# A change to a kernel

A Trainium2 kernel in raw Bass. Each change is traced through the code before it is run; then its result is given, and at the end why.

## The inputs

From the reference program:

~~~python
D_MODEL = 1024
BATCH = 1
SEQ = 512
DEPTH = 1
HGRN_HEADS = 4
HGRN_HEAD_DIM = 128
HGRN_WIDTH = HGRN_HEADS * HGRN_HEAD_DIM
HGRN_CHUNK = 64
FOX_HEADS = 8
FOX_HEAD_DIM = 64
FOX_WIDTH = FOX_HEADS * FOX_HEAD_DIM
FOX_QBLOCK = 128
PEER_HEADS = 8
PEER_DK = 256
PEER_DK_HALF = PEER_DK // 2
N_KEYS = 128
N_EXPERTS = N_KEYS * N_KEYS
PEER_TOPK = 16
PEER_CHUNK = 128
RMS_EPS = 1e-6
_IN_SIZES = (HGRN_WIDTH, HGRN_WIDTH, HGRN_WIDTH, HGRN_WIDTH,
             FOX_WIDTH, FOX_WIDTH, FOX_WIDTH, FOX_HEADS,
             D_MODEL, D_MODEL)
IN_WIDTH = sum(_IN_SIZES)
IN_SPLITS = tuple(int(v) for v in np.cumsum(_IN_SIZES)[:-1])
kernel_name = "hgrn2_fox_gated_peer_block"
_drawn_inputs = setup_inputs
def setup_inputs(seed: int = 0) -> dict:
    key = jax.random.key(seed)
    ks = jax.random.split(key, 16)
    f32 = jnp.float32
    nrm = lambda k, shape, s: jax.random.normal(k, shape, f32) * s
    return {
        "x": nrm(ks[0], (BATCH, SEQ, D_MODEL), 1.0),
        "norm_mix_w": 1.0 + nrm(ks[1], (DEPTH, D_MODEL), 0.02),
        "w_in": nrm(ks[2], (DEPTH, D_MODEL, IN_WIDTH), D_MODEL ** -0.5),
        "hgrn_lb_logits": nrm(ks[3], (DEPTH + 1, HGRN_WIDTH), 0.5),
        "hgrn_norm_w": 1.0 + nrm(ks[4], (DEPTH, HGRN_WIDTH), 0.02),
        "fox_f_bias": 2.0 + nrm(ks[5], (DEPTH, FOX_HEADS), 0.5),
        "w_branch_hgrn": nrm(ks[6], (DEPTH, HGRN_WIDTH, D_MODEL), HGRN_WIDTH ** -0.5),
        "w_branch_fox": nrm(ks[7], (DEPTH, FOX_WIDTH, D_MODEL), FOX_WIDTH ** -0.5),
        "w_out": nrm(ks[8], (DEPTH, D_MODEL, D_MODEL), D_MODEL ** -0.5),
        "norm_ffn_w": 1.0 + nrm(ks[9], (DEPTH, D_MODEL), 0.02),
        "peer_w_q": nrm(ks[10], (DEPTH, D_MODEL, PEER_HEADS * PEER_DK), D_MODEL ** -0.5),
        "peer_sub_keys": nrm(ks[11], (DEPTH, PEER_HEADS, 2, N_KEYS, PEER_DK_HALF), PEER_DK_HALF ** -0.5),
        "peer_u": nrm(ks[12], (DEPTH, N_EXPERTS, D_MODEL), D_MODEL ** -0.5),
        "peer_v": nrm(ks[13], (DEPTH, N_EXPERTS, D_MODEL), 0.5),
        "norm_final_w": 1.0 + nrm(ks[14], (D_MODEL,), 0.02),
    }
def setup_inputs(seed=0):
    import zlib
    import numpy as np
    out = dict(_drawn_inputs(seed))
    spreads = {}
    factors = {'hgrn_norm_w': 3.012, 'norm_final_w': 2.874}
    for name, (base, spread) in spreads.items():
        noise = np.random.default_rng([zlib.crc32(name.encode()), seed]).standard_normal(out[name].shape)
        drawn = base * np.exp(spread * noise) if base else spread * noise
        out[name] = __import__('jax').numpy.asarray(drawn.astype(out[name].dtype))
    for name, factor in factors.items():
        out[name] = (out[name] * factor).astype(out[name].dtype)
    return out
~~~

## The kernel

This version passes the check below. Parts that the changes do not touch are left out, as marked.

~~~python
import concourse.bass as bass
from concourse import mybir
from contextlib import ExitStack
F32 = mybir.dt.float32
F32R = mybir.dt.float32r
BF16 = mybir.dt.bfloat16
U32 = mybir.dt.uint32
ALU = mybir.AluOpType
ACT = mybir.ActivationFunctionType
AX = mybir.AxisListType
P = 128
D = 1024
T = 512
KD = D // P
NT = T // P
HH, HF = 4, 8
DHF = 64
FR = 64 + HF
PH = 8
NK = 128
NC = NK
TOPK = 16
EPS = 1e-6
W = KD * P
LOWEST = -3.0e38
RAW, SPL, RING = 4, 8, 4
LEAD = 4
LOAD_LEAD = 7
COL_HF = [512 + P * i for i in range(4)]
COL_HQ = [P * i for i in range(4)]
COL_HI = [1024 + P * i for i in range(4)]
COL_FV = [3072 + P * i for i in range(4)]
COL_FF = [None]
COL_FQ = [2048 + P * i for i in range(4)]
COL_FK = [2560 + P * i for i in range(4)]
COL_GATES = [3592 + P * i for i in range(16)]
COL_HG = [1536 + P * i for i in range(4)]
COLS = COL_HF + COL_HQ + COL_HI + COL_FV + COL_FF + COL_FQ + COL_FK + COL_GATES[:12] + COL_HG + COL_GATES[12:]
N_IN = len(COLS)
# ... lines 40 to 43 left out
NQ = PH * 2
U0 = WQ0 + NQ
V0 = U0 + NC
N_UNITS = V0 + NC
LEVELS = 7
EV_DIAG, EV_OFFX, EV_OFFY, EV_OUT, EV = 7, 8, 9, 10, 11
HG_STEP0 = 10
FX_STEP0 = 32
ON_STEP = [HG_STEP0 + (EV * (h + 1) - 1) // 2 for h in range(HH)]
ROOT_STEP = 34
ROW_STEP = [35, 36, 38, 39]
FIRST = 6
PAIRS_FX = HF // 2
SCORES_STEP = [FX_STEP0] + [FX_STEP0 + 3 * p - 1 for p in range(1, PAIRS_FX)]
BLOCKS = [(0, 3), (0, 2), (0, 0), (1, 3), (1, 2), (1, 0), (0, 1), (1, 1)]
BLOCK_MAX = [1, 3, 3, 4, 6, 6, 7, 8]
P_AT = {3: 0, 2: 512, 0: 896, 1: 1024}
PT_AT = {0: 0, 1: 512, 3: 896, 2: 1024}
TB = 32
QUAD = 4
TS = 3
DT = T - P
S0 = TS * P
TILES = [3, 0, 1, 2]
SLOTS = PH * TOPK
ROWS = 6
NQUAD = DT // QUAD
HOTS = 4
PAIRS = 3
AWS = 3
def exp_events(e):
    return (e // EV) * 8 + min(e % EV, 7) + (1 if e % EV > EV_OFFX else 0)
def gate_no(n):
    if GA0 <= n < HG0:
        return n - GA0
    return n - GA0 - 4 if HG0 + 4 <= n < N_IN else None
def hgrn_slots(n):
    lo = 2 * (n - HG_STEP0)
    return [e for e in (lo, lo + 1) if 0 <= e < EV * HH]
def exp_slot(e):
    return ((e // EV) * LEVELS + e % EV) % 3
def spl_slot(n):
    return n % SPL if n < U0 else n % RING
def spl_before(n):
    return max([m for m in range(max(0, n - SPL), n) if spl_slot(m) == spl_slot(n)], default=None)
def build(nc, xT, w_in, w_ff, c_head, norm_mix, lb_logits, hgrn_norm, fox_bias, w_a, w_b, w_out, norm_ffn, w_q, keys,
          u_t, u_rows, v_tab, norm_final, c_f32, c_mask, c_iota, yT):
    gates_d = nc.dram_tensor("gates_raw", (16, P, T), F32, kind="Internal").ap()
    scores_d = nc.dram_tensor("key_scores", (NT, P, NQ, NK), F32, kind="Internal").ap()
    gelu_d = nc.dram_tensor("gelu_ux", (NC, P, DT), F32, kind="Internal").ap()
    dense_d = nc.dram_tensor("dense_gates", (DT // TB, P, NC * TB), F32, kind="Internal").ap()
    outer = ExitStack()
    def sb(ctx, name, shape, dt=F32):
        return ctx.enter_context(nc.sbuf_tensor(name, shape, dt))
    def sem(name):
        return outer.enter_context(nc.semaphore(name))
    with outer:
        raw = sb(outer, "raw", [P, RAW, W])
        spl_a = sb(outer, "spl_a", [P, 2, RING, W], F32R)
        act = sb(outer, "act", [P, 2, KD, T], F32R)
        ab = sb(outer, "ab", [P, KD, T])
        cst = sb(outer, "cst", [P, 3, P])
        nrm = sb(outer, "nrm", [P, 4, KD])
        ident, ones = cst[:, 0, :], cst[:, 2, :]
        bank = [outer.enter_context(nc.psum_tensor(f"bank{i}", [P, T], F32)) for i in range(6)]
        x_rows = outer.enter_context(nc.psum_tensor("x_rows", [P, 2, T], F32))
        bank += [x_rows[:, 0, :], x_rows[:, 1, :]]
        first_half = ExitStack()
        spl_b = sb(first_half, "spl_b", [P, 2, SPL - RING, W], F32R)
        def spl(n, part, cols):
            s = spl_slot(n)
            return spl_a[:, part, s, cols] if s < RING else spl_b[:, part, s - RING, cols]
        unit_loaded = [sem(f"unit_loaded{i}") for i in range(RAW)]
        ab_hi, ab_lo = sem("ab_hi"), sem("ab_lo")
        hi_done, lo_done, unit_used = sem("hi_done"), sem("lo_done"), sem("unit_used")
# ... lines 119 to 134 left out
        def load_unit(sp, n):
            if n >= RAW:
                sp.wait_ge(lo_done, n - RAW + 1)
            s = n % RAW
            if BR0 <= n < WO0:
                c = (n - BR0) * P
                dst = raw[:, s, :].rearrange("p (k c) -> p k c", k=KD)
                sp.dma_start(dst[:, 0:4, :], w_a[:, c:c + P].rearrange("(k p) c -> p k c", p=P)) \
                    .then_inc(unit_loaded[s], 16)
                sp.dma_start(dst[:, 4:8, :], w_b[:, c:c + P].rearrange("(k p) c -> p k c", p=P)) \
                    .then_inc(unit_loaded[s], 16)
            elif n < U0:
                sp.dma_start(raw[:, s, :].rearrange("p (k c) -> p k c", k=KD), unit_source(n)) \
                    .then_inc(unit_loaded[s], 16)
            else:
                sp.dma_start(raw[:, s, :], unit_source(n)).then_inc(unit_loaded[s], 16)
        def loads_before(n, s):
            return sum(2 if BR0 <= m < WO0 else 1 for m in range(s, n + 1, RAW))
        def last_step(n):
            return n | 3 if HI0 <= n < FF0 else n
        def split_hi(eng, n):
            s = n % RAW
            eng.wait_ge(unit_loaded[s], 16 * loads_before(n, s))
            if spl_before(n) is not None:
                eng.wait_ge(unit_used, last_step(spl_before(n)) + 1)
            eng.activation(spl(n, 0, slice(0, W)), raw[:, s, :], ACT.Copy).then_inc(hi_done, 1)
        def split_lo(eng, n):
            eng.wait_ge(hi_done, n + 1)
            eng.tensor_tensor(spl(n, 1, slice(0, W)), raw[:, n % RAW, :],
                              spl(n, 0, slice(0, W)).bitcast(F32), ALU.subtract).then_inc(lo_done, 1)
        def passes(out, w_hi, w_lo, x_hi, x_lo, first, last):
            nc.tensor.matmul(out, w_hi, x_hi, start=first, stop=False)
            nc.tensor.matmul(out, w_hi, x_lo, start=False, stop=False)
            return nc.tensor.matmul(out, w_lo, x_hi, start=False, stop=last)
# ... lines 169 to 176 left out
        ctx = ExitStack()
        with ctx:
# ... lines 179 to 230 left out
            def pbank(n):
                return bank[n] if n < FIRST else bank[n % 2]
            def level_view(buf, h_size):
                return buf.rearrange("p (b u x) -> p b u x", u=2, x=h_size)
            def sync_mixers(sp):
# ... lines 236 to 241 left out
                load_unit(sp, 1)
                sp.dma_start(cst[:, :, :], c_f32).then_inc(consts_in, 16)
                sp.dma_start(lbt[:, 0:2, :], lb_logits).then_inc(small_in, 16)
                sp.dma_start(nrm[:, 1, :], norm_ffn).then_inc(small_in, 16)
                sp.dma_start(nrm[:, 2, :], norm_final).then_inc(small_in, 16)
                sp.dma_start(hnw[:, :], hgrn_norm).then_inc(small_in, 16)
                sp.dma_start(fbias[:, :], fox_bias).then_inc(small_in, 16)
                load_unit(sp, 2)
                load_unit(sp, 3)
                sp.dma_start(probs[:, 0:8 * P], c_mask).then_inc(mask_in, 16)
                sp.dma_start(probs_t[0:FR, 0:HF * P], c_head).then_inc(mask_in, 16)
                for n in range(4, LOAD_LEAD):
# ... lines 254 to 278 left out
                def link(ins):
                    steps[0] += 1
                    ins.then_inc(pchain, 1)
                    pool.wait_ge(pchain, steps[0])
# ... lines 283 to 310 left out
            def fox_probs(a, i):
                return [probs, probs_b][a][:, P_AT[i]:P_AT[i] + (i + 1) * P]
# ... lines 313 to 431 left out
            def vector_mixers(dve):
                steps = [0]
                def link(ins):
                    steps[0] += 1
                    ins.then_inc(chain, 1)
                    dve.wait_ge(chain, steps[0])
# ... lines 438 to 448 left out
                dve.tensor_tensor(kc[:, 3, :], kc[:, 3, :], kc[:, 1, :], ALU.add)
                link(dve.tensor_tensor(kc[:, 7, :], kc[:, 7, :], kc[:, 5, :], ALU.add))
                dve.tensor_tensor(kc[:, 7, :], kc[:, 7, :], kc[:, 3, :], ALU.add).then_inc(sum_ready, 1)
                dve.wait_ge(small_in, 16 * 5)
                link(dve.tensor_tensor(lbt[:, 4, :], lbt[:, 0, :], lbt[:, 1, :], ALU.max))
                link(dve.tensor_tensor(lbt[:, 2, :], lbt[:, 0, :], lbt[:, 4, :], ALU.subtract))
                dve.tensor_tensor(lbt[:, 3, :], lbt[:, 1, :], lbt[:, 4, :], ALU.subtract).then_inc(lb_diff, 1)
# ... lines 456 to 534 left out
                def fox_out(p):
                    dve.wait_ge(fx_pv, p + 1)
                    dve.tensor_copy(ab[:, 4 + p, :], bank[7][:, :]).then_inc(fx_out, 1)
# ... lines 538 to 757 left out
        ctx = ExitStack()
# ... lines 759 to 790 left out
                def x_chunk(c):
                    sp.dma_start(xbuf[:, c % 2, :], xT[c * P:(c + 1) * P, :]).then_inc(xres_in[c % 2], 16)
# ... lines 793 to 815 left out
            def gpsimd_queries(pool):
                for n in range(BR0, U0):
                    split_lo(pool, n + LEAD)
# ... lines 819 to 923 left out
                def mean_square(c):
                    pe.wait_ge(h_sq, c + 1)
                    nc.tensor.matmul(bank[6][:, :], ones, sqb[:, c % 2, :], start=c == 0, stop=c == KD - 1) \
                        .then_inc(h_ms, 1)
# ... lines 928 to 967 left out
            def _(sp):
                sync_mixers(sp)
                sync_queries(sp)
            @block.gpsimd
            def _(pool):
                gpsimd_mixers(pool)
                gpsimd_queries(pool)
            @block.scalar
            def _(act_e):
                scalar_mixers(act_e)
                scalar_queries(act_e)
            @block.vector
            def _(dve):
                vector_mixers(dve)
                vector_queries(dve)
            @block.tensor
            def _(pe):
                tensor_mixers(pe)
                tensor_queries(pe)
# ... lines 987 to 989 left out
        gates_in = mixbuf[:, 0:8 * DT].rearrange("p (s b c t) -> p s b c t", s=2, c=4, t=TB)
        gelu_in = mixbuf[:, 8 * DT:16 * DT].rearrange("p (s c t) -> p s c t", s=2, c=4)
        rows = sb(outer, "rows", [P, ROWS, D])
        expert = sb(outer, "expert", [P, SLOTS], U32)
        z_row = sb(outer, "z_row", [P, SLOTS])
        g_row = sb(outer, "g_row", [P, SLOTS])
        a_row = sb(outer, "a_row", [P, SLOTS])
# ... lines 997 to 1001 left out
        row_used = sem("row_used")
        z_gelu, a_ready = sem("z_gelu"), sem("a_ready")
        def mix_gates(sp, part_no):
            half = part_no % 2
            sp.dma_start(gates_in[:, half, :, :, :].rearrange("p b c t -> p b (c t)"),
                         dense_d[:, :, part_no * (4 * TB):(part_no + 1) * (4 * TB)].rearrange("b p x -> p b x")) \
                .then_inc(mix_in[half], 16)
        def mix_gelu(sp, part_no):
            half = part_no % 2
            for s in range(4):
                sp.wait_ge(gelu_stored[s], 16 * (part_no + 1))
            sp.dma_start(gelu_in[:, half, :, :],
                         gelu_d[part_no * 4:part_no * 4 + 4, :, :].rearrange("c p t -> p c t")) \
                .then_inc(mix_in[half], 16)
        def gather(pool, g):
            if g < SLOTS:
                pool.wait_ge(expert_ready, g // (2 * TOPK) + 1)
            if g >= ROWS:
                pool.wait_ge(row_used, g - ROWS + 1)
            s = g % SLOTS
            pool.indirect_dma_start(out=rows[:, g % ROWS, :], out_offset=None,
                                    in_=u_rows[:, :] if g < SLOTS else v_rows,
                                    in_offset=bass.IndirectOffsetOnAxis(ap=expert[:, s:s + 1], axis=0)) \
                .then_inc(row_in[g % ROWS], 16)
        def u_dot(dve, g, x):
            row = rows[:, g % ROWS, :]
            dve.wait_ge(row_in[g % ROWS], 16 * (g // ROWS + 1))
            dve.scalar_tensor_tensor(out=row, in0=row, scalar=1.0, in1=x, op0=ALU.mult, op1=ALU.mult,
                                     accum_out=z_row[:, g:g + 1]).then_inc(row_used, 1)
        ctx = ExitStack()
        with ctx:
            gl = sb(ctx, "gl", [P, 4, DT])
            fpair = gl[:, :, :].rearrange("p g t -> p (g t)").rearrange("p (i t) -> p i t", i=3)
            lists = sb(ctx, "lists", [P, 8 * NK])
            knock = lists[:, 0:4 * NK]
            cand = lists[:, 4 * NK:8 * NK].rearrange("p (h a b) -> p h a b", h=2, a=TOPK)
# ... lines 1038 to 1050 left out
            hot = sb(ctx, "hot", [P, HOTS, 2, QUAD, NK])
            hot_words = hot[:, :, :, :, :].rearrange("p q s t k -> p (q s t k)")
            acc = hot_words[:, 0:2 * D].rearrange("p (h d) -> p h d", h=2)
            fnb = hot_words[:, 2 * D:2 * D + 2 * T].rearrange("p (h t) -> p h t", h=2)
            fsq = raw[:, :, :].rearrange("p r w -> p (r w)").rearrange("p (k t) -> p k t", k=KD)
            aws = sb(ctx, "aws", [P, 2, AWS, DT], F32R)
            iota_in, iota_ready = sem("iota_in"), sem("iota_ready")
            sc_loaded = [sem(f"sc_loaded{i}") for i in range(PAIRS)]
            heads_read = sem("heads_read")
            z_free = sem("z_free")
# ... lines 1061 to 1064 left out
            quad_out = sem("quad_out")
            stage_stored = [sem("stage_stored0"), sem("stage_stored1")]
            def small(at):
                return bank[3][:, at:at + 4 * TOPK]
            iota = bank[3][:, 0:P]
            rank = small(P).bitcast(U32).rearrange("p (a s k) -> p a s k", a=2, s=2)
            key_f = small(P + 4 * TOPK).rearrange("p (a s k) -> p a s k", a=2, s=2)
            GATES_MIX_AT, GELU_MIX_AT = [119, 122], [120, 123]
            SCORES_AT = [0, 0, 0, 8, 14, 19, 24, 30, 35, 41, 46, 52, 58, 64, 70, 76]
            EXP_AT = [22, 45, 67, 89]
            SLOTS_AT = [None, 47, 70, 89]
            GATHER_AT = [6, 6, 6, 7, 8, 8, 10, 11, 13, 14, 15, 16, 17, 18, 20, 21, 22, 23, 24, 25, 26, 27, 28, 28,
# ... lines 1077 to 1082 left out
            PAIR_DOTS = [0, 2, 4, 4, 6, 6, 6, 6, 6, 4, 4, 4, 4, 4, 4, 4]
            PAIR_QUADS = [0, 0, 0, 0, 0, 0, 0, 0, 0, 8, 8, 8, 8, 8, 8, 8]
            PIECES = 8
            def quad_chunk(q):
                if q < 32:
                    return 51 + 22 * q // 32
                return 73 + 17 * (q - 32) // 32 if q < 64 else 91 + 3 * (q - 64) // 4
            a_mult, a_hi, a_lo = sem("a_mult"), sem("a_hi"), sem("a_lo")
            bank_final = sem("bank_final")
            f_h, f_sq, f_ms, f_mean, f_root, f_inv, f_out, stored = (
                sem("f_h"), sem("f_sq"), sem("f_ms"), sem("f_mean"), sem("f_root"), sem("f_inv"),
                sem("f_out"), sem("stored"))
            f_pair = sem("f_pair")
            ROW_STEPS = 122
            block = ctx.enter_context(nc.Block())
            @block.sync
            def _(sp):
                def scores(m):
                    if m >= PAIRS:
                        sp.wait_ge(heads_read, m - PAIRS + 1)
                    sp.dma_start(scb[:, m % PAIRS, :, :, :].rearrange("p h s k -> p (h s) k"),
                                 scores_d[TILES[m // 4], :, 4 * (m % 4):4 * (m % 4) + 4, :]) \
                        .then_inc(sc_loaded[m % PAIRS], 16)
                for s in range(2):
                    sp.wait_ge(sc_stored[s], 16 * (NQ // 2))
                scores(0)
                sp.dma_start(iota_f[:, :], c_iota).then_inc(iota_in, 16)
                for m in range(1, PAIRS):
                    scores(m)
                for j in range(2 * NC):
                    for m in range(PAIRS, 16):
                        if SCORES_AT[m] == j:
                            scores(m)
                    if j == GATES_MIX_AT[0]:
                        for half in range(2):
                            sp.wait_ge(stage_stored[half], 16 * (DT // TB // 2))
                    for part_no in range(2):
                        if GATES_MIX_AT[part_no] == j:
                            mix_gates(sp, part_no)
                        if GELU_MIX_AT[part_no] == j:
                            mix_gelu(sp, part_no)
                    if U0 + LOAD_LEAD + j < N_UNITS:
                        load_unit(sp, U0 + LOAD_LEAD + j)
                    part_no = (j - NC) // 4 + 2
                    if j >= NC and j % 4 == 2 and part_no < NC // 4:
                        sp.wait_ge(a_mult, 4 * (part_no - 2) + 4)
                        mix_gates(sp, part_no)
                        mix_gelu(sp, part_no)
                for c in range(KD):
                    sp.wait_ge(f_out, c + 1)
                    sp.dma_start(yT[c * P:(c + 1) * P, :], ab[:, c, :]).then_inc(stored, 16)
                sp.wait_ge(stored, 16 * KD)
            @block.gpsimd
            def _(pool):
                for j in range(NC):
                    split_lo(pool, U0 + LEAD + j)
                    for g in range(len(GATHER_AT)):
                        if GATHER_AT[g] == j:
                            gather(pool, g)
                for g in range(len(GATHER_AT), 2 * SLOTS):
                    gather(pool, g)
                for i in range(3):
                    pool.wait_ge(f_sq, 2 * i + 2)
                    pool.tensor_tensor(fpair[:, i, :], fsq[:, 2 * i, :], fsq[:, 2 * i + 1, :], ALU.add) \
                        .then_inc(f_pair, 1)
            @block.scalar
            def _(act_e):
                def weight_hi(j):
                    act_e.wait_ge(a_mult, j + 1)
                    if j >= AWS:
                        act_e.wait_ge(unit_used, V0 + j - AWS + 1)
                    act_e.activation(aws[:, 0, j % AWS, :], aw[:, j % 2, :], ACT.Copy).then_inc(a_hi, 1)
                act_e.wait_ge(iota_in, 16)
                act_e.activation(iota, iota_f[:, :], ACT.Copy).then_inc(iota_ready, 1)
                for j in range(NC):
                    n = U0 + j
                    split_hi(act_e, n + LEAD)
                    for i in range(NT):
                        if EXP_AT[i] == j:
                            act_e.wait_ge(tk_shift, i + 1)
                            act_e.activation(slot[:, i % 2, 2, :, :], slot[:, i % 2, 2, :, :], ACT.Exp) \
                                .then_inc(tk_exp, 1)
                    act_e.wait_ge(unit_used, n + 1)
                    if j >= 4:
                        act_e.wait_ge(gelu_stored[j % 4], 16 * (j // 4))
                    act_e.activation(gl[:, j % 4, :], bank[j % 2][:, 0:DT], ACT.Gelu).then_inc(z_free, 1)
                    for q in range(NQUAD):
                        if quad_chunk(q) != j:
                            continue
                        b, at = divmod(q * QUAD, TB)
                        act_e.wait_ge(quad_done, q + 1)
                        if at == 0 and b >= 2:
                            act_e.wait_ge(stage_stored[b % 2], 16 * (b // 2))
                        act_e.activation(stage[:, b % 2, :, at:at + QUAD],
                                         bank[4 + q % 2][:, :].rearrange("p (t c) -> p c t", t=QUAD),
                                         ACT.Copy).then_inc(quad_out, 1)
                        if at == TB - QUAD:
                            act_e.wait_ge(quad_out, q + 1)
                            act_e.dma_start(dense_d[b, :, :], stage[:, b % 2, :, :].rearrange("p c t -> p (c t)")) \
                                .then_inc(stage_stored[b % 2], 16)
                    for q in range(NQUAD):
                        if quad_chunk(q) == j + 1:
                            act_e.wait_ge(hot_ready, q + 1)
                            for t in range(QUAD):
                                col = q * QUAD + t
                                ins = act_e.activation(hot[:, q % HOTS, 1, t, :], hot[:, q % HOTS, 1, t, :],
                                                       ACT.Copy, scale=slot_t[:, 2, col:col + 1])
                            ins.then_inc(hotg_ready, 1)
                    act_e.wait_ge(z_free, j + 1)
                    act_e.dma_start(gelu_d[j, :, :], gl[:, j % 4, :]).then_inc(gelu_stored[j % 4], 16)
                    if j == NC - 3:
                        act_e.wait_ge(row_used, SLOTS)
                        act_e.activation(a_row[:, :], z_row[:, :], ACT.Gelu).then_inc(z_gelu, 1)
                    if j == NC - 2:
                        weight_hi(0)
                        weight_hi(1)
                for j in range(NC):
                    if j + 2 < NC:
                        weight_hi(j + 2)
                    if V0 + LEAD + j < N_UNITS:
                        split_hi(act_e, V0 + LEAD + j)
                for c in range(KD):
                    act_e.wait_ge(f_h, c + 1)
                    act_e.activation(fsq[:, c, :], ab[:, c, :], ACT.Square).then_inc(f_sq, 1)
                act_e.wait_ge(f_mean, 1)
                act_e.activation(fnb[:, 1, :], fnb[:, 0, :], ACT.Sqrt).then_inc(f_root, 1)
            @block.vector
            def _(dve):
                count = [0]
# ... lines 1212 to 1234 left out
                    def share(n):
                        return n * (x + 1) // PIECES - n * x // PIECES
# ... lines 1237 to 1341 left out
                def weight_lo(j):
                    dve.wait_ge(a_hi, j + 1)
                    dve.tensor_tensor(aws[:, 1, j % AWS, :], aw[:, j % 2, :], aws[:, 0, j % AWS, :].bitcast(F32),
                                      ALU.subtract).then_inc(a_lo, 1)
                def add_row(g):
                    s = g - SLOTS
                    row = rows[:, g % ROWS, :]
                    dve.wait_ge(row_in[g % ROWS], 16 * (g // ROWS + 1))
                    if s < 2:
                        dve.tensor_scalar(acc[:, s, :], row, a_row[:, s:s + 1], None, ALU.mult) \
                            .then_inc(row_used, 1)
                    else:
                        dve.wait_ge(row_used, g - 1)
                        dve.scalar_tensor_tensor(out=acc[:, s % 2, :], in0=row, scalar=a_row[:, s:s + 1],
                                                 in1=acc[:, s % 2, :], op0=ALU.mult, op1=ALU.add) \
                            .then_inc(row_used, 1)
                dve.wait_ge(iota_ready, 1)
                for i in range(NT):
# ... lines 1360 to 1391 left out
                        weight_lo(j + 2)
                    if V0 + LEAD + j < N_UNITS:
                        split_lo(dve, V0 + LEAD + j)
                for c in range(KD):
                    dve.wait_ge(bank_final, c + 1)
                    dve.tensor_tensor(ab[:, c, :], bank[c][:, :], ab[:, c, :], ALU.add).then_inc(f_h, 1)
                dve.wait_ge(f_ms, 5)
                dve.tensor_scalar(fnb[:, 0, :], bank[0][:, :], 1.0 / D, EPS, ALU.mult, ALU.add).then_inc(f_mean, 1)
                dve.wait_ge(f_root, 1)
                dve.reciprocal(fnb[:, 0, :], fnb[:, 1, :]).then_inc(f_inv, 1)
                dve.wait_ge(f_inv, 1)
                for c in range(KD):
                    dve.scalar_tensor_tensor(out=ab[:, c, :], in0=ab[:, c, :], scalar=nrm[:, 2, c:c + 1],
                                             in1=fnb[:, 0, :], op0=ALU.mult, op1=ALU.mult).then_inc(f_out, 1)
            @block.tensor
            def _(pe):
                def mean_square(i):
                    pe.wait_ge(f_pair if i < 3 else f_sq, i + 1 if i < 3 else i + 4)
                    x = fpair[:, i, :] if i < 3 else fsq[:, i + 3, :]
                    nc.tensor.matmul(bank[0][:, :], ones, x, start=i == 0, stop=i == 4).then_inc(f_ms, 1)
                for j in range(NC):
                    n = U0 + j
                    pe.wait_ge(lo_done, n + 1)
                    if j >= 2:
                        pe.wait_ge(z_free, j - 1)
                    unit_product(bank[j % 2][:, 0:DT], n, act, cols=slice(0, DT)).then_inc(unit_used, 1)
                    for q in range(NQUAD):
                        if quad_chunk(q) != j:
                            continue
                        pe.wait_ge(hotg_ready, q + 1)
                        if q >= 2:
                            pe.wait_ge(quad_out, q - 1)
                        for t in range(QUAD):
                            ins = nc.tensor.matmul(bank[4 + q % 2][:, t * P:(t + 1) * P], hot[:, q % HOTS, 0, t, :],
                                                   hot[:, q % HOTS, 1, t, :], start=True, stop=True)
                        ins.then_inc(quad_done, 1)
                    for i in range(1, NT):
                        if SLOTS_AT[i] == j:
                            pe.wait_ge(tk_slots, i + 1)
                            for a in range(3):
                                ins = nc.tensor.transpose(bank[2][:, a * P:(a + 1) * P],
                                                          slot[:, i % 2, a, :, :].rearrange("p h k -> p (h k)"), ident)
                            ins.then_inc(tk_tr, 1)
                for j in range(NC):
                    n = V0 + j
                    pe.wait_ge(lo_done, n + 1)
                    pe.wait_ge(a_lo, j + 1)
                    if j == 0:
                        pe.wait_ge(quad_out, NQUAD)
                        pe.wait_ge(row_used, SLOTS)
                    for d in (2, 3, 4, 5, 6, 7, 0, 1) if j == 0 else range(KD):
                        if j == 0 and d < 2:
                            pe.wait_ge(z_free, NC - 1 + d)
                        c = slice(d * P, (d + 1) * P)
                        ins = passes(bank[d][:, 0:DT], spl(n, 0, c), spl(n, 1, c),
                                     aws[:, 0, j % AWS, :], aws[:, 1, j % AWS, :], j == 0, j == NC - 1)
                        if j == NC - 1:
                            ins.then_inc(bank_final, 1)
                            if d >= 5:
                                mean_square(d - 5)
                    if j < NC - 1:
                        ins.then_inc(unit_used, 1)
                    if j == NC - 3:
                        pe.wait_ge(row_used, 2 * SLOTS)
                        for d in range(KD):
                            c = slice(d * P, (d + 1) * P)
                            for half in range(2):
                                nc.tensor.matmul(bank[d][:, S0:S0 + P], acc[:, half, c], ident,
                                                 start=False, stop=False)
                mean_square(3)
                mean_square(4)
def kernel(x, norm_mix_w, w_in, hgrn_lb_logits, hgrn_norm_w, fox_f_bias, w_branch_hgrn, w_branch_fox,
           w_out, norm_ffn_w, peer_w_q, peer_sub_keys, peer_u, peer_v, norm_final_w):
    import numpy as np
    import concourse.bacc as bacc
    from concourse.bass_utils import run_bass_kernel_spmd
    c = np.ascontiguousarray
    f = [np.asarray(a) for a in (x, norm_mix_w, w_in, hgrn_lb_logits, hgrn_norm_w, fox_f_bias,
                                 w_branch_hgrn, w_branch_fox, w_out, norm_ffn_w, peer_w_q,
                                 peer_sub_keys, peer_u, peer_v, norm_final_w)]
    (x, norm_mix_w, w_in, hgrn_lb_logits, hgrn_norm_w, fox_f_bias, w_branch_hgrn, w_branch_fox,
     w_out, norm_ffn_w, peer_w_q, peer_sub_keys, peer_u, peer_v, norm_final_w) = f
    s, t = np.meshgrid(np.arange(P), np.arange(P), indexing="ij")
    c_f32 = np.stack([np.eye(P), np.where(t > s, LOWEST / 3, 0.0), np.ones((P, P))], axis=1)
    masks = []
    for l in range(LEVELS):
        hs = 64 >> l
        masks.append((s // (2 * hs) == t // (2 * hs)) & (s % (2 * hs) < hs) & (t % (2 * hs) >= hs))
    masks.append(s == t)
    w_ff, c_head, bias = np.zeros((D, P), np.float32), np.zeros((FR, HF, P), np.float32), np.zeros((FR, 1), np.float32)
    for r0 in (0, 32, 64):
        w_ff[:, r0:r0 + HF] = w_in[0][:, 3584:3584 + HF]
        bias[r0:r0 + HF, 0] = fox_f_bias[0]
        c_head[r0:r0 + HF, :, :] = np.eye(HF)[:, :, None]
    arrays = {
        "xT": c(x[0].T),
        "w_in": c(w_in[0]),
        "w_ff": w_ff,
        "c_head": c_head.reshape(FR, HF * P),
        "norm_mix": c(norm_mix_w[0].reshape(KD, P).T),
        "lb_logits": c(hgrn_lb_logits.reshape(2, HH, P).transpose(2, 0, 1)),
        "hgrn_norm": c(hgrn_norm_w[0].reshape(HH, P).T),
        "fox_bias": bias,
        "w_a": c(w_branch_hgrn[0]),
        "w_b": c(w_branch_fox[0]),
        "w_out": c(w_out[0]),
        "norm_ffn": c(norm_ffn_w[0].reshape(KD, P).T),
        "w_q": c(peer_w_q[0]),
        "keys": c(peer_sub_keys[0].reshape(NQ, NK, P).transpose(2, 0, 1)),
        "u_t": c(peer_u[0].reshape(NK, NC, KD, P).transpose(1, 3, 2, 0).reshape(NC, P, W)),
        "u_rows": c(peer_u[0]),
        "v_tab": c(peer_v[0].reshape(NK, NC, D)),
        "norm_final": c(norm_final_w.reshape(KD, P).T),
        "c_f32": c_f32.astype(np.float32),
        "c_mask": c(np.stack(masks, axis=1).reshape(P, 8 * P).astype(np.float32)),
        "c_iota": c(np.broadcast_to(np.arange(P, dtype=np.float32), (P, P))),
    }
    nc = bacc.Bacc("TRN2", target_bir_lowering=False, num_devices=1)
    args = {n: nc.dram_tensor("in_" + n, a.shape, mybir.dt.from_np(a.dtype), kind="ExternalInput").ap()
            for n, a in arrays.items()}
    y = nc.dram_tensor("out_yT", (D, T), F32, kind="ExternalOutput").ap()
    build(nc, yT=y, **args)
    r = run_bass_kernel_spmd(nc, [{"in_" + n: a for n, a in arrays.items()}], core_ids=[0])
    return c(np.asarray(r.results[0]["out_yT"]).T)[None]
~~~

## The check

Each version is built for the chip and then run in the instruction-level simulator with its race detector on. The run must end, and the outputs must be finite and agree with the reference within bounds. A version can fail by a data race, a semaphore race, a deadlock, NaN or inf, wrong values, a read of memory that it has not written, or a refusal by the build. The simulator fills memory that was never written with NaN and refuses most reads of bytes that still belong to an earlier tile.

## Change 1, to the kernel above

~~~diff
--- before.py
+++ after.py
@@ -71,6 +71,7 @@
 HOTS = 4
 PAIRS = 3
 AWS = 3
+LAST = 2
 def exp_events(e):
     return (e // EV) * 8 + min(e % EV, 7) + (1 if e % EV > EV_OFFX else 0)
 def gate_no(n):
@@ -87,7 +88,7 @@
 def spl_before(n):
     return max([m for m in range(max(0, n - SPL), n) if spl_slot(m) == spl_slot(n)], default=None)
 def build(nc, xT, w_in, w_ff, c_head, norm_mix, lb_logits, hgrn_norm, fox_bias, w_a, w_b, w_out, norm_ffn, w_q, keys,
-          u_t, u_rows, v_tab, norm_final, c_f32, c_mask, c_iota, yT):
+          u_t, u_rows, v_tab, norm_final, c_f32, c_mask, c_iota, y):
     gates_d = nc.dram_tensor("gates_raw", (16, P, T), F32, kind="Internal").ap()
     scores_d = nc.dram_tensor("key_scores", (NT, P, NQ, NK), F32, kind="Internal").ap()
     gelu_d = nc.dram_tensor("gelu_ux", (NC, P, DT), F32, kind="Internal").ap()
@@ -103,7 +104,7 @@
         act = sb(outer, "act", [P, 2, KD, T], F32R)
         ab = sb(outer, "ab", [P, KD, T])
         cst = sb(outer, "cst", [P, 3, P])
-        nrm = sb(outer, "nrm", [P, 4, KD])
+        nrm = sb(outer, "nrm", [P, 16, KD])
         ident, ones = cst[:, 0, :], cst[:, 2, :]
         bank = [outer.enter_context(nc.psum_tensor(f"bank{i}", [P, T], F32)) for i in range(6)]
         x_rows = outer.enter_context(nc.psum_tensor("x_rows", [P, 2, T], F32))
@@ -243,7 +244,6 @@
                 sp.dma_start(cst[:, :, :], c_f32).then_inc(consts_in, 16)
                 sp.dma_start(lbt[:, 0:2, :], lb_logits).then_inc(small_in, 16)
                 sp.dma_start(nrm[:, 1, :], norm_ffn).then_inc(small_in, 16)
-                sp.dma_start(nrm[:, 2, :], norm_final).then_inc(small_in, 16)
                 sp.dma_start(hnw[:, :], hgrn_norm).then_inc(small_in, 16)
                 sp.dma_start(fbias[:, :], fox_bias).then_inc(small_in, 16)
                 load_unit(sp, 2)
@@ -449,7 +449,7 @@
                 dve.tensor_tensor(kc[:, 3, :], kc[:, 3, :], kc[:, 1, :], ALU.add)
                 link(dve.tensor_tensor(kc[:, 7, :], kc[:, 7, :], kc[:, 5, :], ALU.add))
                 dve.tensor_tensor(kc[:, 7, :], kc[:, 7, :], kc[:, 3, :], ALU.add).then_inc(sum_ready, 1)
-                dve.wait_ge(small_in, 16 * 5)
+                dve.wait_ge(small_in, 16 * 4)
                 link(dve.tensor_tensor(lbt[:, 4, :], lbt[:, 0, :], lbt[:, 1, :], ALU.max))
                 link(dve.tensor_tensor(lbt[:, 2, :], lbt[:, 0, :], lbt[:, 4, :], ALU.subtract))
                 dve.tensor_tensor(lbt[:, 3, :], lbt[:, 1, :], lbt[:, 4, :], ALU.subtract).then_inc(lb_diff, 1)
@@ -990,6 +990,7 @@
         gates_in = mixbuf[:, 0:8 * DT].rearrange("p (s b c t) -> p s b c t", s=2, c=4, t=TB)
         gelu_in = mixbuf[:, 8 * DT:16 * DT].rearrange("p (s c t) -> p s c t", s=2, c=4)
         rows = sb(outer, "rows", [P, ROWS, D])
+        aws = sb(outer, "aws", [P, 2, AWS, DT], F32R)
         expert = sb(outer, "expert", [P, SLOTS], U32)
         z_row = sb(outer, "z_row", [P, SLOTS])
         g_row = sb(outer, "g_row", [P, SLOTS])
@@ -1031,7 +1032,6 @@
         ctx = ExitStack()
         with ctx:
             gl = sb(ctx, "gl", [P, 4, DT])
-            fpair = gl[:, :, :].rearrange("p g t -> p (g t)").rearrange("p (i t) -> p i t", i=3)
             lists = sb(ctx, "lists", [P, 8 * NK])
             knock = lists[:, 0:4 * NK]
             cand = lists[:, 4 * NK:8 * NK].rearrange("p (h a b) -> p h a b", h=2, a=TOPK)
@@ -1051,9 +1051,9 @@
             hot = sb(ctx, "hot", [P, HOTS, 2, QUAD, NK])
             hot_words = hot[:, :, :, :, :].rearrange("p q s t k -> p (q s t k)")
             acc = hot_words[:, 0:2 * D].rearrange("p (h d) -> p h d", h=2)
-            fnb = hot_words[:, 2 * D:2 * D + 2 * T].rearrange("p (h t) -> p h t", h=2)
-            fsq = raw[:, :, :].rearrange("p r w -> p (r w)").rearrange("p (k t) -> p k t", k=KD)
-            aws = sb(ctx, "aws", [P, 2, AWS, DT], F32R)
+            final_w = lists[:, :].rearrange("p (h d) -> p h d", h=2)
+            square = hot_words[:, 2 * D:3 * D].rearrange("p (h d) -> p h d", h=2)
+            fin = sb(ctx, "fin", [P, NT, 6])
             iota_in, iota_ready = sem("iota_in"), sem("iota_ready")
             sc_loaded = [sem(f"sc_loaded{i}") for i in range(PAIRS)]
             heads_read = sem("heads_read")
@@ -1070,6 +1070,7 @@
             rank = small(P).bitcast(U32).rearrange("p (a s k) -> p a s k", a=2, s=2)
             key_f = small(P + 4 * TOPK).rearrange("p (a s k) -> p a s k", a=2, s=2)
             GATES_MIX_AT, GELU_MIX_AT = [119, 122], [120, 123]
+            FINAL_W_AT = 110
             SCORES_AT = [0, 0, 0, 8, 14, 19, 24, 30, 35, 41, 46, 52, 58, 64, 70, 76]
             EXP_AT = [22, 45, 67, 89]
             SLOTS_AT = [None, 47, 70, 89]
@@ -1088,11 +1089,13 @@
                     return 51 + 22 * q // 32
                 return 73 + 17 * (q - 32) // 32 if q < 64 else 91 + 3 * (q - 64) // 4
             a_mult, a_hi, a_lo = sem("a_mult"), sem("a_hi"), sem("a_lo")
-            bank_final = sem("bank_final")
-            f_h, f_sq, f_ms, f_mean, f_root, f_inv, f_out, stored = (
-                sem("f_h"), sem("f_sq"), sem("f_ms"), sem("f_mean"), sem("f_root"), sem("f_inv"),
+            bank_final, row_h, final_in = sem("bank_final"), sem("row_h"), sem("final_in")
+            row_sum, f_sq, f_bias, f_root, f_inv, f_wide, f_out, stored = (
+                sem("row_sum"), sem("f_sq"), sem("f_bias"), sem("f_root"), sem("f_inv"), sem("f_wide"),
                 sem("f_out"), sem("stored"))
-            f_pair = sem("f_pair")
+            out_bank = [bank[2:4], bank[4:6], bank[0:2]]
+            row_bank = x_rows[:, :, :].rearrange("p b t -> p (b t)")
+            SUM_SQ0, SUM_SQ1, BIAS, ROOT, INV = range(5)
             ROW_STEPS = 122
             block = ctx.enter_context(nc.Block())
             @block.sync
@@ -1123,15 +1126,25 @@
                             mix_gelu(sp, part_no)
                     if U0 + LOAD_LEAD + j < N_UNITS:
                         load_unit(sp, U0 + LOAD_LEAD + j)
+                    if j == FINAL_W_AT:
+                        sp.wait_ge(tk_slots, NT)
+                        sp.dma_start(lists[:, :], norm_final).then_inc(final_in, 16)
                     part_no = (j - NC) // 4 + 2
                     if j >= NC and j % 4 == 2 and part_no < NC // 4:
                         sp.wait_ge(a_mult, 4 * (part_no - 2) + 4)
                         mix_gates(sp, part_no)
                         mix_gelu(sp, part_no)
-                for c in range(KD):
-                    sp.wait_ge(f_out, c + 1)
-                    sp.dma_start(yT[c * P:(c + 1) * P, :], ab[:, c, :]).then_inc(stored, 16)
-                sp.wait_ge(stored, 16 * KD)
+                sp.wait_ge(f_out, 1)
+                sp.dma_start(y[S0:S0 + P, :], acc[:, 0, :]).then_inc(stored, 16)
+                for i in range(TS):
+                    for half in range(2):
+                        if half == 0:
+                            sp.wait_ge(f_wide, i + 1)
+                        else:
+                            sp.wait_ge(f_out, i + 2)
+                        sp.dma_start(y[i * P:(i + 1) * P, half * T:(half + 1) * T],
+                                     rows[:, i, half * T:(half + 1) * T]).then_inc(stored, 16)
+                sp.wait_ge(stored, 16 * (2 * TS + 1))
             @block.gpsimd
             def _(pool):
                 for j in range(NC):
@@ -1141,10 +1154,6 @@
                             gather(pool, g)
                 for g in range(len(GATHER_AT), 2 * SLOTS):
                     gather(pool, g)
-                for i in range(3):
-                    pool.wait_ge(f_sq, 2 * i + 2)
-                    pool.tensor_tensor(fpair[:, i, :], fsq[:, 2 * i, :], fsq[:, 2 * i + 1, :], ALU.add) \
-                        .then_inc(f_pair, 1)
             @block.scalar
             def _(act_e):
                 def weight_hi(j):
@@ -1193,7 +1202,6 @@
                     if j == NC - 3:
                         act_e.wait_ge(row_used, SLOTS)
                         act_e.activation(a_row[:, :], z_row[:, :], ACT.Gelu).then_inc(z_gelu, 1)
-                    if j == NC - 2:
                         weight_hi(0)
                         weight_hi(1)
                 for j in range(NC):
@@ -1201,11 +1209,25 @@
                         weight_hi(j + 2)
                     if V0 + LEAD + j < N_UNITS:
                         split_hi(act_e, V0 + LEAD + j)
-                for c in range(KD):
-                    act_e.wait_ge(f_h, c + 1)
-                    act_e.activation(fsq[:, c, :], ab[:, c, :], ACT.Square).then_inc(f_sq, 1)
-                act_e.wait_ge(f_mean, 1)
-                act_e.activation(fnb[:, 1, :], fnb[:, 0, :], ACT.Sqrt).then_inc(f_root, 1)
+                    if j == NC - 3:
+                        act_e.wait_ge(row_sum, 1)
+                        act_e.activation(square[:, :, :].rearrange("p h d -> p (h d)"), acc[:, 0, :], ACT.Square,
+                                         accum_out=fin[:, TS, SUM_SQ0:SUM_SQ0 + 1]).then_inc(f_sq, 1)
+                        act_e.wait_ge(f_bias, 1)
+                        act_e.activation(fin[:, TS, ROOT:ROOT + 1], fin[:, TS, BIAS:BIAS + 1], ACT.Sqrt) \
+                            .then_inc(f_root, 1)
+                for i in range(TS):
+                    for half in range(2):
+                        act_e.wait_ge(bank_final, 2 * i + half + 1)
+                        act_e.activation(square[:, half, :], out_bank[i][half][:, :], ACT.Square,
+                                         accum_out=fin[:, i, half:half + 1]).then_inc(f_sq, 1)
+                    act_e.wait_ge(f_sq, 2 * i + 3)
+                    act_e.wait_ge(f_bias, i + 2)
+                    act_e.activation(fin[:, i, ROOT:ROOT + 1], fin[:, i, SUM_SQ1:SUM_SQ1 + 1], ACT.Sqrt,
+                                     bias=fin[:, i, BIAS:BIAS + 1], scale=1.0 / D).then_inc(f_root, 1)
+                    act_e.wait_ge(f_inv, i + 2)
+                    act_e.activation(rows[:, i, 0:T], rows[:, ROWS - 1, 0:T] if i % 2 else rows[:, ROWS - 2, 0:T],
+                                     ACT.Copy, scale=fin[:, i, INV:INV + 1]).then_inc(f_wide, 1)
             @block.vector
             def _(dve):
                 count = [0]
@@ -1347,9 +1369,12 @@
                     s = g - SLOTS
                     row = rows[:, g % ROWS, :]
                     dve.wait_ge(row_in[g % ROWS], 16 * (g // ROWS + 1))
-                    if s < 2:
-                        dve.tensor_scalar(acc[:, s, :], row, a_row[:, s:s + 1], None, ALU.mult) \
-                            .then_inc(row_used, 1)
+                    if s == 0:
+                        dve.wait_ge(row_h, 1)
+                        dve.scalar_tensor_tensor(out=acc[:, 0, :], in0=row, scalar=a_row[:, 0:1], in1=row_bank,
+                                                 op0=ALU.mult, op1=ALU.add).then_inc(row_used, 1)
+                    elif s == 1:
+                        dve.tensor_scalar(acc[:, 1, :], row, a_row[:, 1:2], None, ALU.mult).then_inc(row_used, 1)
                     else:
                         dve.wait_ge(row_used, g - 1)
                         dve.scalar_tensor_tensor(out=acc[:, s % 2, :], in0=row, scalar=a_row[:, s:s + 1],
@@ -1392,23 +1417,55 @@
                         weight_lo(j + 2)
                     if V0 + LEAD + j < N_UNITS:
                         split_lo(dve, V0 + LEAD + j)
-                for c in range(KD):
-                    dve.wait_ge(bank_final, c + 1)
-                    dve.tensor_tensor(ab[:, c, :], bank[c][:, :], ab[:, c, :], ALU.add).then_inc(f_h, 1)
-                dve.wait_ge(f_ms, 5)
-                dve.tensor_scalar(fnb[:, 0, :], bank[0][:, :], 1.0 / D, EPS, ALU.mult, ALU.add).then_inc(f_mean, 1)
-                dve.wait_ge(f_root, 1)
-                dve.reciprocal(fnb[:, 0, :], fnb[:, 1, :]).then_inc(f_inv, 1)
-                dve.wait_ge(f_inv, 1)
-                for c in range(KD):
-                    dve.scalar_tensor_tensor(out=ab[:, c, :], in0=ab[:, c, :], scalar=nrm[:, 2, c:c + 1],
-                                             in1=fnb[:, 0, :], op0=ALU.mult, op1=ALU.mult).then_inc(f_out, 1)
+                    if j == NC - 4:
+                        dve.wait_ge(row_used, 2 * SLOTS)
+                        dve.tensor_tensor(acc[:, 0, :], acc[:, 0, :], acc[:, 1, :], ALU.add).then_inc(row_sum, 1)
+                    if j == NC - 3:
+                        dve.wait_ge(f_sq, 1)
+                        dve.tensor_scalar(fin[:, TS, BIAS:BIAS + 1], fin[:, TS, SUM_SQ0:SUM_SQ0 + 1], 1.0 / D, EPS,
+                                          ALU.mult, ALU.add).then_inc(f_bias, 1)
+                    if j == NC - 2:
+                        dve.wait_ge(final_in, 16)
+                        dve.wait_ge(f_root, 1)
+                        dve.reciprocal(fin[:, TS, INV:INV + 1], fin[:, TS, ROOT:ROOT + 1]).then_inc(f_inv, 1)
+                        dve.wait_ge(f_inv, 1)
+                        dve.scalar_tensor_tensor(out=acc[:, 0, :], in0=acc[:, 0, :], scalar=fin[:, TS, INV:INV + 1],
+                                                 in1=lists[:, :], op0=ALU.mult, op1=ALU.mult).then_inc(f_out, 1)
+                for i in range(TS):
+                    wide = rows[:, ROWS - 1, 0:T] if i % 2 else rows[:, ROWS - 2, 0:T]
+                    dve.wait_ge(bank_final, 2 * i + 1)
+                    if i == 2:
+                        dve.wait_ge(f_wide, 1)
+                    dve.tensor_tensor(wide, out_bank[i][0][:, :], final_w[:, 0, :], ALU.mult)
+                    dve.wait_ge(f_sq, 2 * i + 2)
+                    dve.tensor_scalar(fin[:, i, BIAS:BIAS + 1], fin[:, i, SUM_SQ0:SUM_SQ0 + 1], 1.0 / D, EPS,
+                                      ALU.mult, ALU.add).then_inc(f_bias, 1)
+                    dve.wait_ge(f_root, i + 2)
+                    dve.reciprocal(fin[:, i, INV:INV + 1], fin[:, i, ROOT:ROOT + 1]).then_inc(f_inv, 1)
+                    dve.wait_ge(f_inv, i + 2)
+                    dve.scalar_tensor_tensor(out=rows[:, i, T:2 * T], in0=out_bank[i][1][:, :],
+                                             scalar=fin[:, i, INV:INV + 1], in1=final_w[:, 1, :],
+                                             op0=ALU.mult, op1=ALU.mult).then_inc(f_out, 1)
             @block.tensor
             def _(pe):
-                def mean_square(i):
-                    pe.wait_ge(f_pair if i < 3 else f_sq, i + 1 if i < 3 else i + 4)
-                    x = fpair[:, i, :] if i < 3 else fsq[:, i + 3, :]
-                    nc.tensor.matmul(bank[0][:, :], ones, x, start=i == 0, stop=i == 4).then_inc(f_ms, 1)
+                def residual(out, tile, last):
+                    for k in range(KD):
+                        ins = nc.tensor.matmul(out[k // 4][:, k % 4 * P:(k % 4 + 1) * P],
+                                               ab[:, k, tile * P:(tile + 1) * P], ident,
+                                               start=k % 4 == 0, stop=last and k % 4 == 3)
+                    return ins
+                def expert_product(j, i):
+                    for half in range(2):
+                        d = slice(half * T, (half + 1) * T)
+                        t = slice(i * P, (i + 1) * P)
+                        ins = passes(out_bank[i][half][:, :], aws[:, 0, j % AWS, t], aws[:, 1, j % AWS, t],
+                                     spl(V0 + j, 0, d), spl(V0 + j, 1, d), False, j == NC - 1)
+                        if j == NC - 1:
+                            ins.then_inc(bank_final, 1)
+                    return ins
+                def expert_ready_for(j):
+                    pe.wait_ge(lo_done, V0 + j + 1)
+                    pe.wait_ge(a_lo, j + 1)
                 for j in range(NC):
                     n = U0 + j
                     pe.wait_ge(lo_done, n + 1)
@@ -1432,34 +1489,24 @@
                                 ins = nc.tensor.transpose(bank[2][:, a * P:(a + 1) * P],
                                                           slot[:, i % 2, a, :, :].rearrange("p h k -> p (h k)"), ident)
                             ins.then_inc(tk_tr, 1)
-                for j in range(NC):
-                    n = V0 + j
-                    pe.wait_ge(lo_done, n + 1)
-                    pe.wait_ge(a_lo, j + 1)
-                    if j == 0:
-                        pe.wait_ge(quad_out, NQUAD)
-                        pe.wait_ge(row_used, SLOTS)
-                    for d in (2, 3, 4, 5, 6, 7, 0, 1) if j == 0 else range(KD):
-                        if j == 0 and d < 2:
-                            pe.wait_ge(z_free, NC - 1 + d)
-                        c = slice(d * P, (d + 1) * P)
-                        ins = passes(bank[d][:, 0:DT], spl(n, 0, c), spl(n, 1, c),
-                                     aws[:, 0, j % AWS, :], aws[:, 1, j % AWS, :], j == 0, j == NC - 1)
-                        if j == NC - 1:
-                            ins.then_inc(bank_final, 1)
-                            if d >= 5:
-                                mean_square(d - 5)
-                    if j < NC - 1:
-                        ins.then_inc(unit_used, 1)
-                    if j == NC - 3:
-                        pe.wait_ge(row_used, 2 * SLOTS)
-                        for d in range(KD):
-                            c = slice(d * P, (d + 1) * P)
-                            for half in range(2):
-                                nc.tensor.matmul(bank[d][:, S0:S0 + P], acc[:, half, c], ident,
-                                                 start=False, stop=False)
-                mean_square(3)
-                mean_square(4)
+                pe.wait_ge(quad_out, NQUAD)
+                residual(out_bank[0], 0, False)
+                residual(out_bank[1], 1, False)
+                pe.wait_ge(row_used, SLOTS)
+                residual([x_rows[:, 0, :], x_rows[:, 1, :]], TS, True).then_inc(row_h, 1)
+                for j in range(NC - LAST):
+                    expert_ready_for(j)
+                    for i in range(TS):
+                        if j == 0 and i == 2:
+                            pe.wait_ge(z_free, NC)
+                            residual(out_bank[2], 2, False)
+                        ins = expert_product(j, i)
+                    ins.then_inc(unit_used, 1)
+                for i in range(TS):
+                    for j in range(NC - LAST, NC):
+                        if i == 0:
+                            expert_ready_for(j)
+                        expert_product(j, i)
 def kernel(x, norm_mix_w, w_in, hgrn_lb_logits, hgrn_norm_w, fox_f_bias, w_branch_hgrn, w_branch_fox,
            w_out, norm_ffn_w, peer_w_q, peer_sub_keys, peer_u, peer_v, norm_final_w):
     import numpy as np
@@ -1501,7 +1548,7 @@
         "u_t": c(peer_u[0].reshape(NK, NC, KD, P).transpose(1, 3, 2, 0).reshape(NC, P, W)),
         "u_rows": c(peer_u[0]),
         "v_tab": c(peer_v[0].reshape(NK, NC, D)),
-        "norm_final": c(norm_final_w.reshape(KD, P).T),
+        "norm_final": c(np.broadcast_to(norm_final_w, (P, D))),
         "c_f32": c_f32.astype(np.float32),
         "c_mask": c(np.stack(masks, axis=1).reshape(P, 8 * P).astype(np.float32)),
         "c_iota": c(np.broadcast_to(np.arange(P, dtype=np.float32), (P, P))),
@@ -1509,7 +1556,7 @@
     nc = bacc.Bacc("TRN2", target_bir_lowering=False, num_devices=1)
     args = {n: nc.dram_tensor("in_" + n, a.shape, mybir.dt.from_np(a.dtype), kind="ExternalInput").ap()
             for n, a in arrays.items()}
-    y = nc.dram_tensor("out_yT", (D, T), F32, kind="ExternalOutput").ap()
-    build(nc, yT=y, **args)
+    y = nc.dram_tensor("out_y", (T, D), F32, kind="ExternalOutput").ap()
+    build(nc, y=y, **args)
     r = run_bass_kernel_spmd(nc, [{"in_" + n: a for n, a in arrays.items()}], core_ids=[0])
-    return c(np.asarray(r.results[0]["out_yT"]).T)[None]
+    return c(np.asarray(r.results[0]["out_y"]))[None]
~~~

### Trace

1. The diff, hunk by hunk.
 - `LAST = 2`; argument `yT` becomes `y`; `nrm` grows from 4 to 16 rows (+384 bytes per partition).
 - The `norm_final` load leaves `small_in`; the wait falls to `16 * 4`.
 - `aws` moves to `outer`. `fpair`, `fnb`, `fsq` go; `final_w` (over `lists`), `square` (over `hot_words`) and `fin` (96 bytes) arrive.
 - New semaphores, `out_bank` (banks 2-3, 4-5, 0-1), and `row_bank` over banks 6-7.
 - SP: `norm_final` into `lists` at j = 110; new row-major stores. Pool: pair sums removed.
 - ACT: `weight_hi(0)` and `weight_hi(1)` move from NC-2 to NC-3; new tail with Squares, roots, scales.
 - DVE: `add_row` seeds from `row_bank`; new tail. PE: residual transposes, token-major expert products, last two units regrouped by tile.
 - Host: broadcast norm weight and a (T, D) output.

2. `small_in`. The printed increments were lb_logits, norm_ffn, norm_final, hnw and fbias, five; four remain. `16 * 4` is their full sum. `nrm[:, 2, :]` has lost its printed reader as well.

3. Is `lists` free for the weight? SP runs `sp.wait_ge(tk_slots, NT)` before the DMA. The writers and readers of knock and cand are in left-out lines. `lists` has 8 * 128 = 1024 words, matching (P, D). DVE waits `final_in, 16` at j = NC-2, before its first read of `lists` and of `final_w`. One DMA makes that count.

4. Can the earlier `weight_hi` block? At ACT j = 125 the call waits for `a_mult` 1 and 2. Suppose DVE reaches `add_row(SLOTS)` first and waits for `row_h`. PE must then finish U steps 126 and 127. Step 127 needs `z_free` 126, incremented at ACT j = 125 before the block. `split_hi` at j = 125 covers unit U0+129. PE then waits `quad_out` 96 (last quad chunk is 91 + 93 // 4 = 114) and `row_used` SLOTS, and issues `row_h`. None needs ACT beyond j = 125. The `z_free, NC` wait comes after `row_h`, so no cycle appears in printed lines. The position of the first `a_mult` is left out.

5. Residual layout. `ab[:, k, tile]` as stationary with `ident` gives [token, 128 d] at columns k % 4 * 128. At k % 4 == 0 `start` clears the bank's bits; columns for k = 1, 2, 3 find them clear and overwrite. The expert products then run with first False and accumulate. Shapes: `aws` t is 128 keys by 128 tokens, `spl` d is 128 keys by 512, and the output is one full 2 KiB bank. Values come out right.

6. Banks overwritten. Banks 0 and 1 wait `z_free` 128, after both last Gelu reads. Banks 6 and 7 wait `row_used` SLOTS. Banks 2-5 wait `quad_out` 96; no printed reader of banks 2 or 3 follows that point, while the helpers that use them are left out.

7. Ring counts. `weight_hi(127)` waits `unit_used` V0+125, which PE reaches after j = 124; slot 127 % 3 = 1 was 124's. Units 126 and 127 sit in aws slots 0 and 1 and spl slots apart, and no later write reaches them, so missing increments for j = 126 and 127 starve nobody: the last `split_hi`, V0+127, needs only V0+124.

8. Row tile. `add_row` s = 0 reads SBUF `row` and PSUM `row_bank`, one PSUM input, legal on DVE. s = 2 waits `row_used` SLOTS+1, covering s = 0. DVE at j = 124 sums both accumulators; ACT at 125 waits `row_sum`, squares, DVE at 125 waits `f_sq` 1, ACT waits `f_bias` 1, DVE at 126 waits `f_root` 1. ACT at 125 issues `weight_hi(127)` before its Square, and DVE's `weight_lo(127)` precedes its `f_sq` wait, so the chain runs.

9. Tail counts. For i = 0: Squares make `f_sq` 2 and 3; DVE bias makes `f_bias` 2; ACT waits 3 and 2; root makes `f_root` 2; inverse makes `f_inv` 2; `f_wide` 1, `f_out` 2. For i = 2: 6 and 7, 4, 4, 4, 3, 4. SP waits match, and `stored` totals 16 * 7. The root argument is sum1 / D + (sum0 / D + EPS), the right mean square.

10. `rows` as staging. DVE has waited `row_used` 2 * SLOTS, so gathers are over. `wide` uses rows 4, 5, 4; the third write waits `f_wide` 1. ACT reads `wide` after `f_inv`, a later DVE instruction's increment. ACT writes `rows[:, i, 0:T]` and DVE the other half, so these are disjoint.

11. Who reads each output bank in the tail? ACT: `act_e.wait_ge(bank_final, 2 * i + half + 1)` then Square from `out_bank[i][half]`. DVE: `dve.wait_ge(bank_final, 2 * i + 1)` then `dve.tensor_tensor(wide, out_bank[i][0][:, :], final_w[:, 0, :], ALU.mult)`. With i = 0, both wait for `bank_final` 1 and both read bank 2, all 128 partitions. Does anything order them? DVE's `f_sq, 2 * i + 2` wait stands after the `wide` instruction; ACT's `f_bias` wait stands after both Squares. For i = 1 the pair is bank 4 with `bank_final` 3; for i = 2, bank 0 with 5, where DVE also waits `f_wide` 1, which says nothing of Square 2. So the reads are unordered three times. With i = 0 both engines have finished earlier work or are close to it, and one PE increment releases them together over 512 columns.

12. Does read against read matter? The Trainium skill's PSUM page states that any two of the three engines on one bank and quadrant collide, ScalarE read with VectorE read included, with an error and wrong data, and asks for semaphores per bank. The second half is safe: DVE reads `out_bank[i][1]` only after `f_root` i + 2, which follows both Squares. PE meanwhile writes other banks.

13. Weighing. Counts, layout and ring slots close on printed lines, and so does the deadlock question but for the position of the first `a_mult`. The surviving fault is the unordered pair of ACT and DVE reads of `out_bank[i][0]`, first at bank 2 after `bank_final` 1. No printed line separates them, and the timing favours overlap. What remains uncertain is whether the check reports a bank conflict between two readers. The forecast is a PSUM bank conflict there.

Verdict before the run: it fails with a data race (chance of passing: 40 in 100).

### Result

The version failed with a data race.

~~~text
PsumBankConflict: PSUM bank conflict (core 0): DVE READ(bank2) and the earlier Activation READ(bank2) both use PSUM bank 2, partitions 0-31, and nothing orders them: the earlier instruction is Activation instruction #1424 and engine DVE is only synchronized with Activation instructions through #1423.
Prior Instruction I-9438 : ACT Activation wait:S[bank_final]>=1 out=[dt.float32@hot_set+2048:[[4096, 128], [1, 512]], dt.float32@fin_set:[[24, 128], [1, 1]]] in=[dt.float32@bank2_set:[[512, 128], [1, 512]], 0, 1, 0] func=ActivationFunctionType.Square  update:S[f_sq]++1
Current Instruction I-12155 : DVE TensorTensor wait:S[bank_final]>=1 out=[dt.float32@rows_set+4096:[[6144, 128], [1, 512]]] in=[dt.float32@bank2_set:[[512, 128], [1, 512]], dt.float32@lists_set:[[1024, 128], [1, 512]]] op=AluOpType.mult 
~~~

## Trying a fix

Step 11 found this fault. Activation #1424 (I-9438) is the i = 0 Square, I-12155 the `wide` multiply; both wait `bank_final` 1 and read bank 2. The multiply must wait for that Square. Moving the existing `f_sq`, `2 * i + 2` wait ahead covers all three tiles.

~~~diff
--- before.py
+++ after.py
@@ -1437,6 +1437,6 @@
                     if i == 2:
                         dve.wait_ge(f_wide, 1)
+                    dve.wait_ge(f_sq, 2 * i + 2)
                     dve.tensor_tensor(wide, out_bank[i][0][:, :], final_w[:, 0, :], ALU.mult)
-                    dve.wait_ge(f_sq, 2 * i + 2)
                     dve.tensor_scalar(fin[:, i, BIAS:BIAS + 1], fin[:, i, SUM_SQ0:SUM_SQ0 + 1], 1.0 / D, EPS,
                                       ALU.mult, ALU.add).then_inc(f_bias, 1)
~~~

The row tile's Square makes `f_sq` 1, so tile i's first Square makes `2 * i + 2`, and the multiply then follows it on banks 2, 4 and 0. That Square needs nothing from the same tile's multiply, so no cycle arises, and no count or space changes. The second halves already follow `f_root`. The remaining risk is a later fault in the tail or wrong values, which the stopped run could not show. Chance of passing: 87 in 100.

The patched version passed the check.

The run confirms that the moved wait orders the two reads and that the whole tail passes, with no second fault behind the first; it was not run on a chip. The patch cures the fault. It gives up the overlap of `wide` with the first half's Square, which the bank forbids. The `BIAS` step stands behind `wide` in the vector queue in both orders. Banks 4 and 0 are mended by the same line.

## Why change 1 failed

The deciding rule is in the Trainium skill's PSUM page: two different engines may not use one bank and quadrant at once, two readers included. Before the change only DVE read the output banks at the end, and ACT squared `ab` in SBUF after `f_h`, so the pair could not arise. A run on a chip would raise the collision error and could return wrong data where the two reads overlap in time.

The trace in hindsight. Step 11 decided it, and step 12 gave the rule; both hold. Recounted, the tail values in step 9 hold (`f_sq` 2 to 7, `f_bias` and `f_root` to 4, `stored` 16 * 7), as do the last quad chunk 114 and the ring slots. The first result settles the doubt in step 13 whether the checker reports two readers. Step 3, the first `a_mult` in step 4 and the helpers on banks 2 and 3 in step 6 rested on left-out lines; the patched version keeps those lines and passes, which answers them for the simulator only.

To carry over. When a change makes two of TensorE, ScalarE and VectorE use one PSUM bank in the same 32-partition quadrant, two readers and disjoint columns included, check that one engine's access waits for the other's; a shared wait on the matmul's semaphore orders neither against the other.
